# A change to a kernel

A Trainium2 kernel in raw Bass. Each change is traced through the code before it is run; then its result is given, and at the end why.

## The inputs

From the reference program:

~~~python
D_MODEL = 1024
BATCH = 1
SEQ = 256
DEPTH = 1
DEC_BATCH = 8
DEC_SEQ = 8
PAST_LEN = 2048
PAGE_SIZE = 128
D_CONV = D_MODEL // 2
CONV_WIDTH = 3
D_POOL = D_MODEL // 2
POOL_WINDOWS = (2, 4, 8, 16)
N_POOL_GROUPS = len(POOL_WINDOWS)
POOL_GROUP = D_POOL // N_POOL_GROUPS
POOL_HIST = max(POOL_WINDOWS) - 1
D_IN_PROJ = 3 * D_CONV + D_POOL + 2 * D_MODEL
SPLITS = [D_CONV, 2 * D_CONV, 3 * D_CONV, 3 * D_CONV + D_POOL, 3 * D_CONV + D_POOL + D_MODEL]
N_EXPERTS = 32
TOP_K = 4
D_EXPERT = D_MODEL
SWIGLU_LIMIT = 7.0
SWIGLU_ALPHA = 1.702
MOE_BLOCK = 128
LN_EPS = 1e-5
DEEPNORM_ALPHA = (2 * DEPTH) ** 0.25
DEEPNORM_BETA = (8 * DEPTH) ** -0.25
kernel_name = "hybrid_conv_pool_moe_decode_step"
_drawn_inputs = setup_inputs
def setup_inputs(seed: int = 0) -> dict:
    key = jax.random.key(seed)
    ks = jax.random.split(key, 26)
    def nrm(k, shape, scale):
        return jax.random.normal(k, shape, jnp.float32) * scale
    L, D, E, F = DEPTH, D_MODEL, N_EXPERTS, D_EXPERT
    return {
        "x_prompt": nrm(ks[0], (BATCH, SEQ, D), 1.0),
        "x_sample": nrm(ks[1], (DEC_BATCH, DEC_SEQ, D), 1.0),
        "c_prompt": nrm(ks[2], (BATCH, D), 1.0),
        "c_sample": nrm(ks[3], (DEC_BATCH, D), 1.0),
        "state_conv": nrm(ks[4], (L, DEC_BATCH, CONV_WIDTH - 1, D_CONV), 1.0),
        "state_pool": nrm(ks[5], (L, DEC_BATCH, POOL_HIST, D_POOL), 1.0),
        "w_ada": nrm(ks[6], (L, D, 6 * D), 0.5 * D ** -0.5),
        "b_ada": nrm(ks[7], (L, 6 * D), 0.02),
        "w_in": nrm(ks[8], (L, D, D_IN_PROJ), D ** -0.5),
        "conv_w": nrm(ks[9], (L, CONV_WIDTH, D_CONV), CONV_WIDTH ** -0.5),
        "w_out_a": nrm(ks[10], (L, D_CONV, D), D_CONV ** -0.5),
        "w_pool": nrm(ks[11], (L, N_POOL_GROUPS, POOL_GROUP, POOL_GROUP), POOL_GROUP ** -0.5),
        "ls_pool": 1.0 + nrm(ks[12], (L, D_POOL), 0.02),
        "w_out_b": nrm(ks[13], (L, D_POOL, D), D_POOL ** -0.5),
        "w_o": nrm(ks[14], (L, D, D), DEEPNORM_BETA * D ** -0.5),
        "ln1_g": 1.0 + nrm(ks[15], (L, D), 0.02),
        "ln1_b": nrm(ks[16], (L, D), 0.02),
        "w_router": nrm(ks[17], (L, D, E), D ** -0.5),
        "b_router": nrm(ks[18], (L, E), 0.01),
        "w_up": nrm(ks[19], (L, E, D, 2 * F), D ** -0.5),
        "b_up": nrm(ks[20], (L, E, 2 * F), 0.02),
        "w_down": nrm(ks[21], (L, E, F, D), DEEPNORM_BETA * F ** -0.5),
        "b_down": nrm(ks[22], (L, E, D), 0.02),
        "ln2_g": 1.0 + nrm(ks[23], (L, D), 0.02),
        "ln2_b": nrm(ks[24], (L, D), 0.02),
    }
def setup_inputs(seed=0):
    import zlib
    import numpy as np
    out = dict(_drawn_inputs(seed))
    spreads = {}
    factors = {'ls_pool': 33.834,
     'b_router': 26.016,
     'b_up': 26.596,
     'b_down': 42.538,
     'ln2_g': 24.454,
     'ln2_b': 23.958,
     'ln1_g': 2.679,
     'state_conv': 4.571,
     'ln1_b': 5.989}
    for name, (base, spread) in spreads.items():
        noise = np.random.default_rng([zlib.crc32(name.encode()), seed]).standard_normal(out[name].shape)
        drawn = base * np.exp(spread * noise) if base else spread * noise
        out[name] = __import__('jax').numpy.asarray(drawn.astype(out[name].dtype))
    for name, factor in factors.items():
        out[name] = (out[name] * factor).astype(out[name].dtype)
    return out
~~~

## The kernel

This version passes the check below. Parts that the changes do not touch are left out, as marked.

~~~python
from contextlib import ExitStack
import numpy as np
import concourse.bass as bass
from concourse import mybir
F32 = mybir.dt.float32
BF16 = mybir.dt.bfloat16
I32 = mybir.dt.int32
U32 = mybir.dt.uint32
ALU = mybir.AluOpType
ACT = mybir.ActivationFunctionType
AX_X = mybir.AxisListType.X
P = 128
D = 1024
DC = 512
KC = D // P
NP_TOK = 256
NSEQ, TSEQ = 8, 8
NS_TOK = NSEQ * TSEQ
NT = NP_TOK + NS_TOK
ROWS = (P, P, NS_TOK)
NC_ROWS = 1 + NSEQ
HIST_C, HIST_P = 2, 15
WINDOWS = (2, 4, 8, 16)
E = 32
TOPK = 4
SLOTS = 64
MAXR = -(-NT // SLOTS)
# ... lines 28 to 30 left out
ALPHA = 2.0 ** 0.25
C_ID, C_TRI, C_ONE, C_TRI1, C_IOTA, C_INV = 0, 128, 256, 384, 416, 736
C_SEL = C_INV + 4 * HIST_P
C_N = C_SEL + E
RING = 6
CH = 4096
EXPERT_CHUNKS = 6
FRONT_CHUNKS = 24
FRONT = (
    ["c_T", "chan_T"] + ["ada0", "mod_T"] + [f"x_T{k}" for k in range(KC)] + ["conv_hist_T", "pool_hist_T"]
    + [f"proj{m}" for m in (4, 5, 6, 7, 8, 9, 10, 11, 0, 1, 2, 3, 12, 13, 14, 15)]
    + [f"proj{m}" for m in range(16, 32)]
# ... lines 43 to 50 stand in the diff
PER_ROUND = [1, 1, 1, 1, 2, 1, 3, 2]
def front_place(name):
    n = FRONT.index(name)
    return n % 8, n // 8
def front_uses(bank):
    return len([n for n in range(len(FRONT)) if n % 8 == bank])
def program(nc, a, o):
    ctx = ExitStack()
    with ctx:
        def sb(name, shape, dt=F32):
            return ctx.enter_context(nc.sbuf_tensor(name, shape, dt))
        def sem(name):
            return ctx.enter_context(nc.semaphore(name))
        ring = sb("ring", [P, RING, CH])
        front = sb("front", [P, 18720])
        hx = sb("hx", [P, 3, D])
        tail_rows = sb("tail_rows", [P, 4 * D])
        const = sb("const", [P, C_N])
        small = sb("small", [P, 700])
        table = sb("table", [1, 192], I32)
        top_index = sb("top_index", [P, 3, 8], U32)
        mod_rows = nc.dram_tensor("mod_rows", [NC_ROWS, 6 * D], F32)
        bank = [ctx.enter_context(nc.psum_tensor(f"bank{b}", [P, 512], F32)) for b in range(8)]
        def region(t, at, *shape):
            n = int(np.prod(shape))
            v = t[:, at:at + n]
            if len(shape) == 2:
                return v.rearrange("p (a b) -> p a b", a=shape[0])
            if len(shape) == 3:
                return v.rearrange("p (a b c) -> p a b c", a=shape[0], b=shape[1])
            return v
        ident = const[:, C_ID:C_ID + P]
# ... lines 83 to 97 left out
        yg_T = region(front, 10852, 4, NT)
        ga_T = region(front, 12132, KC, NT)
        gb_T = region(front, 14692, KC, NT)
        sum_p = region(front, 17252, 2, HIST_P + NP_TOK)
        sum_s = region(front, 17800, 2, NSEQ, HIST_P + TSEQ)
        keep_s = region(front, 18168, 4, NSEQ, HIST_C)
        keep_ps = region(front, 18232, 4, NSEQ, HIST_P)
        c_rows = region(front, 12132, D)
        chan_rows = region(front, 13156, P)
        conv_hist = region(front, 10852, DC)
        pool_hist = region(front, 11364, DC)
        mod = region(tail_rows, 0, 3, 512)
        b_ada_rows = region(tail_rows, 1536, 3, 512)
        sg_c = region(small, 0, KC, NC_ROWS)
        sc_T = region(small, 72, KC, NC_ROWS)
        chan = region(small, 144, 16)
# ... lines 114 to 119 stand in the diff
        S_gate = region(front, 6664, 3, P)
        x_rows = region(front, 7048, 512)
        up_sel = region(front, 7560, SLOTS // 2).bitcast(BF16)
        glu = region(front, 8292, 2, 256)
        lin = region(front, 8804, 2, 256)
        sig = region(front, 9316, 2, 256)
        act_rows = region(front, 9828, 512)
        act_T = region(front, 10340, 4, P)
        x_T = region(front, 10852, 4, P)
        P_gate = region(front, 11364, NT)
# ... lines 130 to 135 stand in the diff
        mod_T = region(front, 17252 - 0, 4, P)
        stats = region(front, 17252, 12)
        aggr = region(front, 17264, 2)
# ... lines 139 to 144 stand in the diff
        mask = region(front, 17416, 3, E)
        eq = region(front, 17512, 3, E)
        gate = region(front, 17608, 3, E)
        gsum = region(front, 17704, 3)
        rank = region(front, 17707, 3, E)
# ... lines 150 to 154 left out
        bank_full = [sem(f"bank_full{b}") for b in range(8)]
        bank_free = [sem(f"bank_free{b}") for b in range(8)]
        chunk_landed = [sem(f"chunk_landed{s}") for s in range(RING)]
        chunk_used = [sem(f"chunk_used{s}") for s in range(RING)]
        const_landed = sem("const_landed")
        rows_landed = sem("rows_landed")
        x_landed = sem("x_landed")
        hist_landed = sem("hist_landed")
        bada_landed = sem("bada_landed")
# ... lines 164 to 169 left out
        out_stored = sem("out_stored")
# ... lines 171 to 173 left out
        diff_ready = sem("diff_ready")
        conv_ready = sem("conv_ready")
        v_ready = sem("v_ready")
        keep_ready = sem("keep_ready")
# ... lines 178 to 183 stand in the diff
        passed_ready = sem("passed_ready")
        table_ready = sem("table_ready")
        parts_step = sem("parts_step")
        b_up_ready = sem("b_up_ready")
# ... lines 188 to 201 left out
        y_ready = sem("y_ready")
        block = ctx.enter_context(nc.Block())
        def front_slot(n):
            return n % RING
        def expert_slot(c):
            return (c + 2) % RING
        def landed_before(s):
            return len([n for n in range(FRONT_CHUNKS) if n % RING == s])
        def last_result(n):
            if n in (3, 15, 19):
# ... lines 212 to 218 stand in the diff
            if last_result(n) is None:
                s = n % RING
                eng.wait_ge(chunk_used[s], len([m for m in range(n + 1) if m % RING == s and last_result(m) is None]))
            else:
# ... lines 223 to 225 left out
        IN_CHUNK, OUTA_CHUNK, OUTB_CHUNK, O_CHUNK = 4, 20, 21, 22
        def wait_full(eng, name):
            b, n = front_place(name)
            eng.wait_ge(bank_full[b], n + 1)
            return bank[b]
        def wait_read(eng, name):
            b, n = front_place(name)
            eng.wait_ge(bank_free[b], n + 1)
        @block.sync
        def _(sp):
            w_ada = a["w_ada"][0].rearrange("(k p) n -> p k n", p=P)
            w_in = a["w_in"][0].rearrange("(k p) n -> p k n", p=P)
            def front_chunk(n, src, shape):
                s = front_slot(n)
                if n >= RING:
# ... lines 241 to 251 stand in the diff
                                w_ada[:, 2 * i:2 * i + 2, third * 2048:(third + 1) * 2048], (2, 2048))
            front_chunk(OUTA_CHUNK, a["w_out_a"][0].rearrange("(k p) n -> p k n", p=P), (4, D))
            front_chunk(OUTB_CHUNK, a["w_out_b"][0].rearrange("(k p) n -> p k n", p=P), (4, D))
            for i in range(2):
                front_chunk(O_CHUNK + i, a["w_o"][0, i * 512:(i + 1) * 512, :].rearrange("(k p) n -> p k n", p=P),
                            (4, D))
            wait_chunk_read(sp, 18)
            wait_chunk_read(sp, 19)
            sp.wait_ge(mod_stored, 16 * 12)
            sp.dma_start(ring[:, 0, 0:3 * D], mod_rows[0, 2 * D:5 * D].partition_broadcast(P)).then_inc(norm1_landed, 16)
            sp.dma_start(ring[:, 0, 3 * D:], a["ln1_g"][0].partition_broadcast(P)).then_inc(norm1_landed, 16)
            for s in range(NSEQ):
                sp.dma_start(ring[TSEQ * s:TSEQ * (s + 1), 1, 0:3 * D],
                             mod_rows[1 + s, 2 * D:5 * D].partition_broadcast(TSEQ)).then_inc(norm1_landed, 16)
            sp.dma_start(ring[:, 1, 3 * D:], a["ln1_b"][0].partition_broadcast(P)).then_inc(norm1_landed, 16)
            def expert_chunk(c, e):
                s = expert_slot(c)
                if c < 4:
                    j, half = divmod(c, 2)
                    for g in range(2):
                        src = a["w_up"][0][:, half * 512:(half + 1) * 512, g * D + j * 512:g * D + (j + 1) * 512]
                        sp.dma_start(ring[:, s, g * 2048:(g + 1) * 2048].rearrange("p (k m) -> p k m", k=4),
                                     src.rearrange("e (k p) m -> p e k m", p=P)[:, e]).then_inc(chunk_landed[s], 16)
                else:
                    src = a["w_down"][0][:, (c - 4) * 512:(c - 3) * 512, :].rearrange("e (k p) m -> p e k m", p=P)
                    sp.dma_start(ring[:, s, :].rearrange("p (k m) -> p k m", k=4), src[:, e]).then_inc(chunk_landed[s], 16)
            for c in range(EXPERT_CHUNKS):
                if expert_slot(c) < 2:
                    sp.wait_ge(v_ready, 3)
                else:
                    wait_chunk_read(sp, 18 + expert_slot(c))
                expert_chunk(c, 0)
            sp.wait_ge(table_ready, 1)
            ends_with = {1: B_UP[0], 3: B_UP[1], 5: B_DOWN}
            with sp.Fori(1, E) as e:
                rounds_done = sp.value_load(table[0:1, bass.ds(e + 127, 1)], min_val=1, max_val=52)
                for c in range(EXPERT_CHUNKS):
                    if c in ends_with:
                        b = ends_with[c]
                        sp.wait_ge(bank_full[b], rounds_done + front_uses(b))
                    else:
                        s = expert_slot(c)
                        sp.wait_ge(chunk_used[s], rounds_done + used_before(s))
# ... lines 295 to 312 stand in the diff
            rows = ((o["conv_p"][0, 0], 2, 0), (o["conv_s"][0].rearrange("s t d -> (s t) d"), 16, 1),
                    (o["pool_p"][0, 0], 15, 2), (o["pool_s"][0].rearrange("s t d -> (s t) d"), 120, 3))
            for dst, n, i in rows:
                pool.dma_start(dst, state_rows[0:n, i, :]).then_inc(out_stored, 16)
            for n in range(3):
                wait_read(pool, f"ada{n}")
                for q in range(4):
                    pool.dma_start(mod_rows[:, n * 2048 + q * 512:n * 2048 + (q + 1) * 512],
                                   mod[32 * q:32 * q + NC_ROWS, n, :]).then_inc(mod_stored, 16)
            wait_full(pool, "pool3")
            pool.dma_start(w_router, a["w_router"][0].rearrange("(k p) e -> p k e", p=P)).then_inc(router_landed, 16)
            pool.dma_start(b_router, a["b_router"][0].partition_broadcast(P)).then_inc(router_landed, 16)
            pool.wait_ge(mod_stored, 16 * 12)
            pool.dma_start(tail_rows[:, 0:D], mod_rows[0, 5 * D:].partition_broadcast(P)).then_inc(tail_landed, 16)
            for s in range(NSEQ):
                pool.dma_start(tail_rows[TSEQ * s:TSEQ * (s + 1), D:2 * D],
                               mod_rows[1 + s, 5 * D:].partition_broadcast(TSEQ)).then_inc(tail_landed, 16)
            pool.dma_start(tail_rows[:, 2 * D:3 * D], a["ln2_g"][0].partition_broadcast(P)).then_inc(tail_landed, 16)
            pool.dma_start(tail_rows[:, 3 * D:], a["ln2_b"][0].partition_broadcast(P)).then_inc(tail_landed, 16)
            wait_full(pool, "state_ps")
            pool.wait_ge(conv_ready, 4)
            for q in range(3):
                pool.dma_start(b_up_rows[32 * q:32 * q + E, :], a["b_up"][0]).then_inc(bias_landed, 16)
            done = [0]
            def part(ins):
                done[0] += 1
                ins.then_inc(parts_step, 1)
                pool.wait_ge(parts_step, done[0])
            part(pool.memset(b_up_parts, 0.0))
            pool.wait_ge(bias_landed, 48)
            for q in range(3):
                rows, parts = b_up_rows[32 * q:32 * q + E, :], b_up_parts[32 * q:32 * q + E, :]
                for i in range(q):
                    part(pool.tensor_copy(parts, rows))
                    part(pool.tensor_tensor(rows, rows, parts, ALU.subtract))
                part(pool.tensor_copy(parts, rows))
# ... lines 349 to 358 stand in the diff
            mm = nc.tensor.matmul
            def take(name):
                b, n = front_place(name)
                if n:
                    pe.wait_ge(bank_free[b], n)
                return bank[b]
            def done(name, ins):
                ins.then_inc(bank_full[front_place(name)[0]], 1)
            def chunk(n):
                s = front_slot(n)
                pe.wait_ge(chunk_landed[s], 16 * (n // RING + 1))
                return ring[:, s, :]
            pe.wait_ge(const_landed, 16)
            pe.wait_ge(rows_landed, 64)
            ps = take("c_T")
            for k in range(KC):
# ... lines 375 to 379 left out
            def ada(third):
                ps = take(f"ada{third}")
                for i in range(4):
# ... lines 383 to 388 left out
                    if i < 3:
                        last.then_inc(chunk_used[front_slot(ADA_CHUNK[third] + i)], 1)
# ... lines 391 to 398 left out
            pe.wait_ge(x_landed, 32)
# ... lines 400 to 405 left out
            pe.wait_ge(hist_landed, 32)
# ... lines 407 to 433 left out
            for name, r, piece in pieces:
# ... lines 435 to 437 left out
                done(name, last)
# ... lines 439 to 442 left out
            for m in range(8):
                ps = take(f"out_a{m}")
                for k in range(4):
                    last = mm(ps[:, 0:NT], w[:, k, m * P:(m + 1) * P], y_in_T[:, k, :], start=k == 0, stop=k == 3)
                done(f"out_a{m}", last)
            for g in range(4):
                wait_read(pe, f"pool{g}")
            w = chunk(OUTB_CHUNK).rearrange("p (k m) -> p k m", k=4)
            for m in range(8):
                ps = take(f"out_b{m}")
                for k in range(4):
# ... lines 454 to 487 stand in the diff
                for i in range(t + 1):
                    lhs = tri if i == t else ones
                    last = mm(ps[0:ROWS[t], t * E:(t + 1) * E], lhs[0:ROWS[i], 0:ROWS[t]], mask[0:ROWS[i], i, :],
                              start=i == 0, stop=i == t)
            done("rank", last)
            ps = take("counts")
            for t in range(3):
                last = mm(ps[0:E, 0:1], mask[0:ROWS[t], t, :], ones[0:ROWS[t], 0:1], start=t == 0, stop=t == 2)
            done("counts", last)
            pe.wait_ge(rounds_ready, 1)
            ps = take("bounds")
            done("bounds", mm(ps[0:E, 0:1], tri_incl[0:E, :], rounds[0:E, :], start=True, stop=True))
            pe.wait_ge(passed_ready, 1)
            ps = take("table")
            mm(ps[0:1, 0:NROUND], ones[0:E, 0:1], passed[0:E, :], start=True, stop=True)
            mm(ps[0:1, NROUND:2 * NROUND], rounds[0:E, :], passed[0:E, :], start=True, stop=True)
# ... lines 504 to 510 left out
            def gather(n, x_rows_read=None):
# ... lines 512 to 518 left out
                last.then_inc(bank_full[B_X], 1)
            def x_transposes(n, xT_read=None):
# ... lines 521 to 525 left out
                last.then_inc(bank_full[B_XT], 1)
            def combine(n, pieces):
                for i in pieces:
# ... lines 529 to 532 left out
                    pe.wait_ge(bank_free[b], front_uses(b) + PER_ROUND[b] * n + COMBINE_BANKS[:i].count(b))
# ... lines 534 to 540 left out
                    last.then_inc(bank_full[b], 1)
            pe.wait_ge(table_ready, 1)
            G = pe.value_load(table[0:1, 159:160], min_val=1, max_val=52)
            gather(0)
            x_transposes(0)
            pe.wait_ge(b_up_ready, 1)
            with pe.Fori(0, G) as g:
                e = pe.value_load(table[0:1, bass.ds(g, 1)], min_val=0, max_val=E - 1)
                for j in range(2):
                    b = B_UP[j]
                    pe.wait_ge(bank_free[b], g + front_uses(b))
                    if j == 0:
                        pe.wait_ge(sel_ready, g + 1)
                    for h in range(2):
                        at = j * 512 + h * 256
# ... lines 556 to 559 left out
                    for k in range(KC):
# ... lines 561 to 567 left out
                        if k == 3:
                            last.then_inc(chunk_used[s], 1)
                    last.then_inc(bank_full[b], 1)
# ... lines 571 to 576 left out
                last.then_inc(bank_full[B_T], 1)
# ... lines 578 to 584 left out
                last.then_inc(bank_full[B_T], 1)
                for k in range(KC):
# ... lines 587 to 593 left out
                    if k == 3:
                        last.then_inc(chunk_used[s], 1)
                last.then_inc(bank_full[B_DOWN], 1)
            combine(G, range(5))
        @block.scalar
        def _(act):
            AF = nc.scalar.activation
            def free(name, ins):
                ins.then_inc(bank_free[front_place(name)[0]], 1)
            ps = wait_full(act, "c_T")
            AF(sg_c, ps[:, 0:KC * NC_ROWS].rearrange("p (k b) -> p k b", k=KC), ACT.Sigmoid).then_inc(c_sig_ready, 1)
            for m in (4, 5, 6, 7):
                ps = wait_full(act, f"proj{m}")
                free(f"proj{m}", AF(c_T[:, m - 4, :], ps[:, 0:NT], ACT.Copy))
            for m in range(4):
                ps = wait_full(act, f"proj{m}")
                free(f"proj{m}", AF(b_T[:, m, :], ps[:, 0:NT], ACT.Copy))
            for m in range(16, 32):
                ps = wait_full(act, f"proj{m}")
                dst = ga_T if m < 24 else gb_T
                free(f"proj{m}", AF(dst[:, (m - 16) % 8, :], ps[:, 0:NT], ACT.Sigmoid))
# ... lines 615 to 629 stand in the diff
                act.wait_ge(bank_full[B_X], front_uses(B_X) + n + 1)
                AF(x_rows[:, :], bank[B_X][:, :], ACT.Copy).then_inc(x_rows_ready, 1)
            def xT_copy(n):
                act.wait_ge(bank_full[B_XT], front_uses(B_XT) + n + 1)
                AF(x_T[:, :, :], bank[B_XT][:, :].rearrange("p (q s) -> p q s", q=4), ACT.Copy).then_inc(xT_ready, 1)
            act.wait_ge(table_ready, 1)
            G = act.value_load(table[0:1, 159:160], min_val=1, max_val=52)
            x_copy(0)
            xT_copy(0)
            with act.Fori(0, G) as g:
                for j in range(2):
                    act.wait_ge(glu_ready, 2 * g + j + 1)
                    AF(sig[:, j, :], glu[:, j, :], ACT.Sigmoid, scale=SWISH).then_inc(sig_ready, 1)
                x_copy(g + 1)
                act.wait_ge(bank_full[B_T], front_uses(B_T) + 2 * g + 1)
                AF(act_T[:, :, :], bank[B_T][:, :].rearrange("p (q s) -> p q s", q=4), ACT.Copy).then_inc(actT_ready, 1)
                xT_copy(g + 1)
                act.wait_ge(bank_full[B_T], front_uses(B_T) + 2 * g + 2)
                AF(P_gate[0:SLOTS, :], bank[B_T][0:SLOTS, 0:NT], ACT.Copy).then_inc(Pg_ready, 1)
# ... lines 649 to 656 stand in the diff
            steps = [0]
            origin = [0]
            step_sem = [dve_step]
            def step(ins):
                steps[0] += 1
                ins.then_inc(step_sem[0], 1)
                dve.wait_ge(step_sem[0], origin[0] + steps[0])
            def signal(ins, sem, value):
                ins.then_inc(sem, 1)
                dve.wait_ge(sem, value)
            def free(name, ins):
                b, n = front_place(name)
                signal(ins, bank_free[b], n + 1)
            TS, TT, STT = v.tensor_scalar, v.tensor_tensor, v.scalar_tensor_tensor
# ... lines 671 to 678 left out
            dve.wait_ge(bada_landed, 64)
            def ada(third):
                ps = wait_full(dve, f"ada{third}")
                for q in range(4):
                    r = slice(32 * q, 32 * q + NC_ROWS)
                    ins = TT(mod[r, third, :], ps[r, :], b_ada_rows[r, third, :], ALU.add)
# ... lines 685 to 731 left out
            for b in range(4):
# ... lines 733 to 737 left out
                for j in (1, 2):
                    step(STT(yp, z_p[:, b, j:j + NP_TOK], tap(j), yp, ALU.mult, ALU.add))
                    step(STT(ys, z_s[:, b, :, j:j + TSEQ], tap(j), ys, ALU.mult, ALU.add))
                signal(TT(y_in_T[:, b, :], y_in_T[:, b, :], b_T[:, b, :], ALU.mult), conv_ready, b + 1)
            for g in range(4):
                ps = wait_full(dve, f"pool{g}")
                free(f"pool{g}", TS(yg_T[:, g, :], ps[:, 0:NT], chan[:, 12 + g:13 + g], None, ALU.mult))
            ada(1)
            ada(2)
            for m in range(KC):
                ps = wait_full(dve, f"out_a{m}")
                wait_read(dve, f"proj{16 + m}")
                free(f"out_a{m}", TT(ga_T[:, m, :], ga_T[:, m, :], ps[:, 0:NT], ALU.mult))
            for m in range(KC):
                ps = wait_full(dve, f"out_b{m}")
                wait_read(dve, f"proj{24 + m}")
                step(TT(gb_T[:, m, :], gb_T[:, m, :], ps[:, 0:NT], ALU.mult))
# ... lines 755 to 761 stand in the diff
                step(v.bn_aggr(aggr[0:r, :], stats[0:r, :]))
                normed[0] += 1
# ... lines 764 to 801 stand in the diff
            by_e = lambda t: t.to_broadcast([P, 3, E])
            experts = iota[:, 0:E].unsqueeze(1).to_broadcast([P, 3, E])
            signal(TT(eq, L, by_e(top[:, :, 0:1]), ALU.subtract), logit_ready, 1)
            step(TT(mask, experts, by_e(top_f[:, :, 0:1]), ALU.is_equal))
            dve.wait_ge(exp_ready, 1)
            for k in range(1, TOPK):
                step(TT(eq, experts, by_e(top_f[:, :, k:k + 1]), ALU.is_equal))
                ins = TT(mask, mask, eq, ALU.add)
                step(ins) if k < TOPK - 1 else signal(ins, mask_ready, 1)
            step(TT(gate, gate, mask, ALU.mult))
            step(v.reduce_sum(gsum, gate, AX_X))
            step(v.reciprocal(gsum, gsum))
            signal(TT(gate, gate, by_e(gsum.unsqueeze(2)), ALU.mult), softmax_ready, 1)
            ps = wait_full(dve, "rank")
            step(v.memset(rank, -1.0))
            for t in range(3):
                r = ROWS[t]
                ins = STT(rank[0:r, t, :], ps[0:r, t * E:(t + 1) * E], 1.0, mask[0:r, t, :], ALU.add, ALU.mult)
# ... lines 820 to 822 left out
            ps = wait_full(dve, "counts")
            free("counts", v.tensor_copy(count[0:E, :], ps[0:E, 0:1]))
            step(TS(rounds[0:E, :], count[0:E, :], float(SLOTS), 1.0, ALU.is_gt, ALU.add))
            for i in range(2, MAXR):
                ins = STT(rounds[0:E, :], count[0:E, :], float(i * SLOTS), rounds[0:E, :], ALU.is_gt, ALU.add)
                step(ins) if i < MAXR - 1 else signal(ins, rounds_ready, 1)
            ps = wait_full(dve, "bounds")
            free("bounds", v.tensor_copy(bound[0:E, :], ps[0:E, 0:1]))
            signal(TS(passed[0:E, :], iota[0:E, 0:NROUND], bound[0:E, :], None, ALU.is_ge), passed_ready, 1)
            ps = wait_full(dve, "table")
# ... lines 833 to 835 left out
            free("table", v.tensor_copy(table[0:1, 2 * NROUND:2 * NROUND + E], ps[0:1, 2 * NROUND:2 * NROUND + E]))
# ... lines 837 to 839 left out
            ps = wait_full(dve, "gate_T")
            free("gate_T", v.tensor_copy(P_gate[0:E, :], ps[0:E, 0:NT]))
# ... lines 842 to 845 left out
            G = dve.value_load(table[0:1, 159:160], min_val=1, max_val=52)
# ... lines 847 to 854 left out
            def add_up(n):
                used = {6: 0, 7: 0}
                for i, b in enumerate(COMBINE_BANKS):
                    used[b] += 1
                    value = front_uses(b) + PER_ROUND[b] * n + used[b]
                    dve.wait_ge(bank_full[b], value)
                    signal(TT(Y[:, i, :], Y[:, i, :], bank[b][:, :], ALU.add), bank_free[b], value)
# ... lines 862 to 867 left out
            with dve.Fori(0, G) as g:
                steps[0] = 0
                origin[0] = g * PER_LOOP + before
                e = dve.value_load(table[0:1, bass.ds(g + 1, 1)], min_val=0, max_val=E - 1)
                base = dve.value_load(table[0:1, bass.ds(g + NROUND + 1, 1)], min_val=0, max_val=(MAXR - 1) * SLOTS)
                dve.wait_ge(bank_full[B_X], g + front_uses(B_X) + 1)
                one_hots(g + 1, e, base)
                for j in range(2):
                    b = B_UP[j]
                    dve.wait_ge(bank_full[b], g + front_uses(b) + 1)
                    signal(TS(glu[:, j, :], bank[b][:, 0:256], LIMIT, None, ALU.min), glu_ready, 2 * g + j + 1)
                    signal(TS(lin[:, j, :], bank[b][:, 256:512], -LIMIT, LIMIT, ALU.max, ALU.min), bank_free[b],
                           g + front_uses(b) + 1)
                    step(STT(lin[:, j, :], lin[:, j, :], 1.0, glu[:, j, :], ALU.add, ALU.mult))
                    dve.wait_ge(sig_ready, 2 * g + j + 1)
                    signal(TT(act_rows[:, j * 256:(j + 1) * 256], lin[:, j, :], sig[:, j, :], ALU.mult), act_ready, 2 * g + j + 1)
                select_bias(g + 1, e)
                add_up(g)
# ... lines 886 to 904 stand in the diff
OUTPUTS = {"y_p": (1, NP_TOK, D), "y_s": (NSEQ, TSEQ, D), "conv_p": (1, 1, HIST_C, DC), "pool_p": (1, 1, HIST_P, DC),
           "conv_s": (1, NSEQ, HIST_C, DC), "pool_s": (1, NSEQ, HIST_P, DC)}
def constants():
    c = np.zeros((P, C_N), np.float32)
# ... lines 909 to 911 left out
    c[:, C_TRI1:C_TRI1 + E] = np.triu(np.ones((P, E)))
    c[:, C_IOTA:C_IOTA + NT] = np.arange(NT)
    for g, w in enumerate(WINDOWS):
        c[:, C_INV + g * HIST_P:C_INV + (g + 1) * HIST_P] = 1.0 / np.minimum(w, np.arange(HIST_P) + 1)
    for q in range(3):
        c[32 * q:32 * q + E, C_SEL:C_SEL + E] = np.eye(E)
# ... lines 918 to 929 left out
~~~

## The check

Each version is built for the chip and then run in the instruction-level simulator with its race detector on. The run must end, and the outputs must be finite and agree with the reference within bounds. A version can fail by a data race, a semaphore race, a deadlock, NaN or inf, wrong values, a read of memory that it has not written, or a refusal by the build. The simulator fills memory that was never written with NaN and refuses most reads of bytes that still belong to an earlier tile.

## Change 1, to the kernel above

~~~diff
--- before.py
+++ after.py
@@ -43,8 +43,8 @@
     + [f"pool{g}" for g in range(4)]
     + ["state_cp", "state_cs", "state_pp", "state_ps"] + ["ada1", "ada2"]
     + [f"out_a{m}" for m in range(8)] + [f"out_b{m}" for m in range(8)]
-    + [f"o{t}{h}" for t in range(3) for h in range(2)]
-    + [f"v_T{k}" for k in range(KC)] + ["logits", "rank", "counts", "bounds", "table", "gate_T"]
+    + ["o00", "o01", "o10", "o11", "v_T00", "v_T01", "o2", "logits0", "v_T10", "v_T11", "logits1", "v_T20", "v_T21",
+       "logits2", "rank", "counts", "bounds", "table", "gate_T"]
 )
 B_UP, B_X, B_DOWN, B_T, B_XT, B_C = (0, 1), 2, 3, 4, 5, (6, 7)
 COMBINE_BANKS = (6, 7, 6, 7, 6)
@@ -114,6 +114,7 @@
         state_rows = region(front, 0, 4, DC)
         V = region(front, 0, 3, D)
         b_up_rows = region(front, 3072, 2 * D)
+        norm1_rows = region(front, 3072, 2, D)
         b_up_parts = region(front, 5120, D).bitcast(BF16)
         v_T = region(front, 8292, KC, NT)
         S = region(front, 6472, 3, SLOTS)
@@ -130,6 +131,7 @@
         O_rows = region(front, 11684, 2, 512)
         Y = region(front, 14692, 5, 512)
         y2_rows = region(front, 12708, 512)
+        Y_2 = region(front, 13220, 512)
         w_pool = region(small, 160, 4, P)
         w_router = region(small, 160, KC, E)
         b_router = region(small, 672 - 256, E)
@@ -139,6 +141,7 @@
         rstd = region(front, 17266, 1)
         ln_rows = region(front, 10852, D)
         rstd2 = region(front, 17267, 1)
+        shift = region(front, 17268, 1)
         L = region(front, 17272, 3, E)
         top = region(front, 17368, 3, 8)
         top_f = region(front, 17392, 3, 8)
@@ -178,6 +181,12 @@
         logit_ready = sem("logit_ready")
         var_ready = sem("var_ready")
         sqrt_ready = sem("sqrt_ready")
+        rstd_ready = sem("rstd_ready")
+        row_normed = sem("row_normed")
+        o2_moved = sem("o2_moved")
+        norm1_again = sem("norm1_again")
+        h_step = sem("h_step")
+        h_ready = sem("h_ready")
         exp_ready = sem("exp_ready")
         mask_ready = sem("mask_ready")
         rounds_ready = sem("rounds_ready")
@@ -212,7 +221,7 @@
                 return f"ada{(3, 15, 19).index(n)}"
             if 4 <= n < 12:
                 return f"proj{4 * IN_ORDER[n - 4] + 3}"
-            return {20: "out_a7", 21: "out_b7", 23: "o21"}.get(n)
+            return {20: "out_a7", 21: "out_b7", 23: "o2"}.get(n)
         def used_before(s):
             return len([n for n in range(FRONT_CHUNKS) if n % RING == s and last_result(n) is None])
         def wait_chunk_read(eng, n):
@@ -241,11 +250,26 @@
                     wait_chunk_read(sp, n - RING)
                 dst = ring[:, s, :].rearrange("p (a b) -> p a b", a=shape[0])
                 sp.dma_start(dst, src).then_inc(chunk_landed[s], 16)
+            sp.dma_start(const[:, :], a["const"]).then_inc(const_landed, 16)
+            sp.dma_start(c_rows[0:1, :], a["c_prompt"]).then_inc(rows_landed, 16)
+            sp.dma_start(c_rows[1:NC_ROWS, :], a["c_sample"]).then_inc(rows_landed, 16)
+            sp.dma_start(chan_rows[0:12, :], a["conv_w"][0].rearrange("j (b i) -> (j b) i", i=P)).then_inc(rows_landed, 16)
+            sp.dma_start(chan_rows[12:16, :], a["ls_pool"][0].rearrange("(b i) -> b i", i=P)).then_inc(rows_landed, 16)
             for i in range(4):
                 front_chunk(ADA_CHUNK[0] + i, w_ada[:, 2 * i:2 * i + 2, 0:2048], (2, 2048))
+                if i == 0:
+                    for q in range(4):
+                        src = a["b_ada"][0].rearrange("(n q m) -> n q m", n=3, q=4)[:, q, :]
+                        sp.dma_start(b_ada_rows[32 * q:32 * q + NC_ROWS, :, :], src.partition_broadcast(NC_ROWS)).then_inc(bada_landed, 16)
+                if i == 1:
+                    sp.dma_start(hx[:, 0:2, :], a["x_prompt"][0].rearrange("(t p) d -> p t d", p=P)).then_inc(x_landed, 16)
+                    sp.dma_start(hx[0:NS_TOK, 2, :], a["x_sample"].rearrange("s t d -> (s t) d")).then_inc(x_landed, 16)
             for i in range(8):
                 m = IN_ORDER[i]
                 front_chunk(IN_CHUNK + i, w_in[:, :, m * 512:(m + 1) * 512], (8, 512))
+                if i == 1:
+                    sp.dma_start(conv_hist[0:NSEQ * HIST_C, :], a["state_conv"][0].rearrange("s t d -> (s t) d")).then_inc(hist_landed, 16)
+                    sp.dma_start(pool_hist[0:NSEQ * HIST_P, :], a["state_pool"][0].rearrange("s t d -> (s t) d")).then_inc(hist_landed, 16)
             for third in (1, 2):
                 for i in range(4):
                     front_chunk(ADA_CHUNK[third] + i,
@@ -295,18 +319,6 @@
                     expert_chunk(c, e)
         @block.gpsimd
         def _(pool):
-            pool.dma_start(const[:, :], a["const"]).then_inc(const_landed, 16)
-            pool.dma_start(c_rows[0:1, :], a["c_prompt"]).then_inc(rows_landed, 16)
-            pool.dma_start(c_rows[1:NC_ROWS, :], a["c_sample"]).then_inc(rows_landed, 16)
-            pool.dma_start(chan_rows[0:12, :], a["conv_w"][0].rearrange("j (b i) -> (j b) i", i=P)).then_inc(rows_landed, 16)
-            pool.dma_start(chan_rows[12:16, :], a["ls_pool"][0].rearrange("(b i) -> b i", i=P)).then_inc(rows_landed, 16)
-            for q in range(4):
-                src = a["b_ada"][0].rearrange("(n q m) -> n q m", n=3, q=4)[:, q, :]
-                pool.dma_start(b_ada_rows[32 * q:32 * q + NC_ROWS, :, :], src.partition_broadcast(NC_ROWS)).then_inc(bada_landed, 16)
-            pool.dma_start(hx[:, 0:2, :], a["x_prompt"][0].rearrange("(t p) d -> p t d", p=P)).then_inc(x_landed, 16)
-            pool.dma_start(hx[0:NS_TOK, 2, :], a["x_sample"].rearrange("s t d -> (s t) d")).then_inc(x_landed, 16)
-            pool.dma_start(conv_hist[0:NSEQ * HIST_C, :], a["state_conv"][0].rearrange("s t d -> (s t) d")).then_inc(hist_landed, 16)
-            pool.dma_start(pool_hist[0:NSEQ * HIST_P, :], a["state_pool"][0].rearrange("s t d -> (s t) d")).then_inc(hist_landed, 16)
             pool.dma_start(w_pool, a["w_pool"][0].rearrange("g c d -> c g d")).then_inc(pool_w_landed, 16)
             for name in ("state_cp", "state_cs", "state_pp", "state_ps"):
                 wait_read(pool, name)
@@ -349,10 +361,30 @@
             pool.memset(b_up_rows[0:1, 0:1], 0.0).then_inc(b_up_ready, 1)
             pool.wait_ge(O_cleared, 1)
             pool.dma_start(O_rows[0:E, :, :], a["b_down"][0].rearrange("e (h m) -> e h m", h=2)).then_inc(b_down_landed, 16)
+            pool.wait_ge(b_up_ready, 1)
+            pool.dma_start(norm1_rows[:, 0, :], a["ln1_g"][0].partition_broadcast(P)).then_inc(norm1_again, 16)
+            pool.dma_start(norm1_rows[:, 1, :], a["ln1_b"][0].partition_broadcast(P)).then_inc(norm1_again, 16)
+            pool.wait_ge(norm1_again, 32)
+            for t in range(3):
+                r = ROWS[t]
+                row = hx[0:r, t, :]
+                pool.wait_ge(v_ready, t + 1)
+                pool.tensor_tensor(row, row, norm1_rows[0:r, 0, :], ALU.mult).then_inc(h_step, 1)
+                pool.wait_ge(h_step, 2 * t + 1)
+                pool.tensor_tensor(row, row, norm1_rows[0:r, 1, :], ALU.add).then_inc(h_step, 1)
+                pool.wait_ge(h_step, 2 * t + 2)
+                pool.tensor_scalar(row, row, ALPHA, 1.0, ALU.mult, ALU.mult).then_inc(h_ready, 1)
             outs = (o["y_p"][0, 0:P], o["y_p"][0, P:2 * P], o["y_s"].rearrange("s t d -> (s t) d"))
-            for t in range(3):
-                pool.wait_ge(y_ready, t + 1)
-                pool.dma_start(outs[t], V[0:ROWS[t], t, :]).then_inc(out_stored, 16)
+            for t in range(2):
+                row = V[:, t, :]
+                pool.wait_ge(row_normed, 4 + t)
+                pool.tensor_tensor(row, row, tail_rows[:, 2 * D:3 * D], ALU.mult).then_inc(h_step, 1)
+                pool.wait_ge(h_step, 7 + 2 * t)
+                pool.tensor_tensor(row, row, tail_rows[:, 3 * D:], ALU.add).then_inc(h_step, 1)
+                pool.wait_ge(h_step, 8 + 2 * t)
+                pool.dma_start(outs[t], row).then_inc(out_stored, 16)
+            pool.wait_ge(y_ready, 1)
+            pool.dma_start(outs[2], V[0:NS_TOK, 2, :]).then_inc(out_stored, 16)
             pool.wait_ge(out_stored, 16 * 7)
         @block.tensor
         def _(pe):
@@ -454,34 +486,46 @@
                     last = mm(ps[:, 0:NT], w[:, k, m * P:(m + 1) * P], yg_T[:, k, :], start=k == 0, stop=k == 3)
                 done(f"out_b{m}", last)
             wo = [chunk(O_CHUNK + i).rearrange("p (k m) -> p k m", k=4) for i in range(2)]
-            for t in range(3):
-                r = ROWS[t]
+            for t in range(2):
                 for h in range(2):
                     ps = take(f"o{t}{h}")
                     for k in range(KC):
                         if t == 0 and h == 0:
                             wait_read(pe, f"out_b{k}")
-                        last = mm(ps[0:r, :], ga_T[:, k, t * P:t * P + r], wo[k // 4][:, k % 4, h * 512:(h + 1) * 512],
+                        last = mm(ps[:, :], ga_T[:, k, t * P:(t + 1) * P], wo[k // 4][:, k % 4, h * 512:(h + 1) * 512],
                                   start=k == 0, stop=k == KC - 1)
-                        if k == 3 and t == 2 and h == 1:
-                            last.then_inc(chunk_used[front_slot(O_CHUNK)], 1)
                     done(f"o{t}{h}", last)
-            pe.wait_ge(v_ready, 3)
+            def v_transposes(t):
+                pe.wait_ge(v_ready, t + 1)
+                r = ROWS[t]
+                for half in range(2):
+                    ps = take(f"v_T{t}{half}")
+                    for i in range(4):
+                        k = 4 * half + i
+                        last = nc.tensor.transpose(ps[:, i * P:i * P + r], V[0:r, t, k * P:(k + 1) * P], ident[0:r, 0:r])
+                    done(f"v_T{t}{half}", last)
+            def logits(t):
+                ps = take(f"logits{t}")
+                for k in range(KC):
+                    if k % 4 == 0:
+                        wait_read(pe, f"v_T{t}{k // 4}")
+                    last = mm(ps[0:ROWS[t], 0:E], v_T[:, k, t * P:t * P + ROWS[t]], w_router[:, k, :],
+                              start=k == 0, stop=k == KC - 1)
+                done(f"logits{t}", last)
+            v_transposes(0)
+            ps = take("o2")
             for k in range(KC):
-                ps = take(f"v_T{k}")
-                for t in range(3):
-                    r = ROWS[t]
-                    last = nc.tensor.transpose(ps[:, t * P:t * P + r], V[0:r, t, k * P:(k + 1) * P], ident[0:r, 0:r])
-                done(f"v_T{k}", last)
+                for h in range(2):
+                    last = mm(ps[64 * h:64 * h + 64, :], ga_T[:, k, 2 * P:NT], wo[k // 4][:, k % 4, h * 512:(h + 1) * 512],
+                              start=k == 0, stop=k == KC - 1)
+                if k == 3:
+                    last.then_inc(chunk_used[front_slot(O_CHUNK)], 1)
+            done("o2", last)
             pe.wait_ge(router_landed, 32)
-            for k in range(KC):
-                wait_read(pe, f"v_T{k}")
-            ps = take("logits")
-            for t in range(3):
-                for k in range(KC):
-                    last = mm(ps[0:ROWS[t], t * E:(t + 1) * E], v_T[:, k, t * P:t * P + ROWS[t]], w_router[:, k, :],
-                              start=k == 0, stop=k == KC - 1)
-            done("logits", last)
+            logits(0)
+            for t in (1, 2):
+                v_transposes(t)
+                logits(t)
             pe.wait_ge(mask_ready, 1)
             ps = take("rank")
             for t in range(3):
@@ -615,15 +659,26 @@
             for i, (name, r) in enumerate((("state_cp", 2), ("state_cs", 16), ("state_pp", 15), ("state_ps", 120))):
                 ps = wait_full(act, name)
                 free(name, AF(state_rows[0:r, i, :], ps[0:r, :], ACT.Copy))
-            def root(n):
+            def root(n, row):
                 r = ROWS[n % 3]
                 act.wait_ge(var_ready, n + 1)
                 AF(rstd[0:r, :], aggr[0:r, 1:2], ACT.Sqrt).then_inc(sqrt_ready, 1)
-            for n in range(3):
-                root(n)
-            for k in range(KC):
-                ps = wait_full(act, f"v_T{k}")
-                free(f"v_T{k}", AF(v_T[:, k, :], ps[:, 0:NT], ACT.Copy))
+                act.wait_ge(rstd_ready, n + 1)
+                AF(row, row, ACT.Identity, bias=shift[0:r, :], scale=rstd[0:r, :]).then_inc(row_normed, 1)
+            def vT_copy(t):
+                r = ROWS[t]
+                for half in range(2):
+                    ps = wait_full(act, f"v_T{t}{half}")[:, :].rearrange("p (k t) -> p k t", k=4)
+                    free(f"v_T{t}{half}", AF(v_T[:, 4 * half:4 * half + 4, t * P:t * P + r], ps[:, :, 0:r], ACT.Copy))
+            root(0, hx[:, 0, :])
+            root(1, hx[:, 1, :])
+            vT_copy(0)
+            ps = wait_full(act, "o2")
+            act.wait_ge(row_normed, 2)
+            AF(ln_rows[0:NS_TOK, 512:], ps[64:P, :], ACT.Copy).then_inc(o2_moved, 1)
+            root(2, hx[0:NS_TOK, 2, :])
+            vT_copy(1)
+            vT_copy(2)
             act.wait_ge(logit_ready, 1)
             AF(gate[:, :, :], eq[:, :, :], ACT.Exp).then_inc(exp_ready, 1)
             def x_copy(n):
@@ -649,8 +704,10 @@
                 act.wait_ge(bank_full[B_DOWN], g + front_uses(B_DOWN) + 1)
                 for h in range(2):
                     AF(O_rows[0:SLOTS, h, :], bank[B_DOWN][64 * h:64 * h + 64, :], ACT.Copy).then_inc(O_ready, 1)
-            for n in range(3, 6):
-                root(n)
+            act.wait_ge(bank_full[COMBINE_BANKS[4]], front_uses(6) + 3 * (G + 1))
+            AF(y2_rows[0:NS_TOK, :], bank[6][64:P, :], ACT.Copy).then_inc(o2_moved, 1)
+            for t in range(3):
+                root(3 + t, V[0:ROWS[t], t, :])
         @block.vector
         def _(dve):
             v = nc.vector
@@ -755,7 +812,7 @@
                 free(f"out_b{m}", TT(ga_T[:, m, :], ga_T[:, m, :], gb_T[:, m, :], ALU.add))
             step(v.memset(Y, 0.0))
             normed = [0]
-            def normalise(dst, row, gain, offset, last):
+            def normalise(row):
                 r = row.shape[0]
                 step(v.bn_stats(stats[0:r, 0:6], row[:, 0:512]))
                 step(v.bn_stats(stats[0:r, 6:12], row[:, 512:]))
@@ -764,38 +821,45 @@
                 signal(TS(aggr[0:r, 1:2], aggr[0:r, 1:2], EPS, None, ALU.add), var_ready, normed[0])
                 dve.wait_ge(sqrt_ready, normed[0])
                 step(v.reciprocal(rstd[0:r, :], rstd[0:r, :]))
-                step(TT(rstd2[0:r, :], rstd[0:r, :], rstd[0:r, :], ALU.mult))
-                step(TT(rstd2[0:r, :], rstd2[0:r, :], aggr[0:r, 1:2], ALU.mult))
+                step(STT(rstd2[0:r, :], rstd[0:r, :], rstd[0:r, :], aggr[0:r, 1:2], ALU.mult, ALU.mult))
                 step(TS(rstd2[0:r, :], rstd2[0:r, :], -0.5, 1.5, ALU.mult, ALU.add))
                 step(TT(rstd[0:r, :], rstd[0:r, :], rstd2[0:r, :], ALU.mult))
-                step(TS(row, row, aggr[0:r, 0:1], rstd[0:r, :], ALU.subtract, ALU.mult))
-                step(TT(row, row, gain, ALU.mult))
-                last(TT(dst, row, offset, ALU.add))
+                signal(STT(shift[0:r, :], aggr[0:r, 0:1], -1.0, rstd[0:r, :], ALU.mult, ALU.mult), rstd_ready, normed[0])
             dve.wait_ge(norm1_landed, 16 * (3 + NSEQ))
+            for i, r in ((0, P), (1, NS_TOK)):
+                vec = ring[0:r, i, 0:3 * D].rearrange("p (i d) -> p i d", i=3)
+                tmp = ln_rows[0:r, :]
+                step(STT(tmp, vec[:, 2, :], 1.0, ring[0:r, 1, 3 * D:], ALU.add, ALU.mult))
+                step(TT(vec[:, 1, :], vec[:, 1, :], tmp, ALU.add))
+                step(STT(vec[:, 2, :], vec[:, 2, :], 1.0, ring[0:r, 0, 3 * D:], ALU.add, ALU.mult))
             dve.wait_ge(out_stored, 64)
             for t in range(3):
                 r = ROWS[t]
                 vec = ring[0:r, 0 if t < 2 else 1, 0:3 * D].rearrange("p (i d) -> p i d", i=3)
                 row = ln_rows[0:r, :]
-                for h in range(2):
-                    ps = wait_full(dve, f"o{t}{h}")
-                    free(f"o{t}{h}", TT(row[:, h * 512:(h + 1) * 512], ps[0:r, :], vec[:, 0, h * 512:(h + 1) * 512], ALU.mult))
-                step(STT(row, hx[0:r, t, :], ALPHA, row, ALU.mult, ALU.add))
-                normalise(hx[0:r, t, :], row, ring[0:r, 0, 3 * D:], ring[0:r, 1, 3 * D:], step)
-                step(STT(V[0:r, t, :], vec[:, 2, :], 1.0, hx[0:r, t, :], ALU.add, ALU.mult))
+                if t < 2:
+                    for h in range(2):
+                        ps = wait_full(dve, f"o{t}{h}")
+                        free(f"o{t}{h}", TT(row[:, h * 512:(h + 1) * 512], ps[0:r, :], vec[:, 0, h * 512:(h + 1) * 512], ALU.mult))
+                else:
+                    dve.wait_ge(o2_moved, 1)
+                    ps = wait_full(dve, "o2")
+                    free("o2", TT(row[:, 0:512], ps[0:r, :], vec[:, 0, 0:512], ALU.mult))
+                    step(TT(row[:, 512:], row[:, 512:], vec[:, 0, 512:], ALU.mult))
+                step(STT(hx[0:r, t, :], hx[0:r, t, :], ALPHA, row, ALU.mult, ALU.add))
+                normalise(hx[0:r, t, :])
+                dve.wait_ge(row_normed, t + 1)
+                step(TT(V[0:r, t, :], hx[0:r, t, :], vec[:, 2, :], ALU.mult))
                 signal(TT(V[0:r, t, :], V[0:r, t, :], vec[:, 1, :], ALU.add), v_ready, t + 1)
             signal(v.memset(O_rows, 0.0), O_cleared, 1)
             dve.wait_ge(router_landed, 32)
             step(v.memset(L, 0.0))
             step(v.memset(top, 0.0))
             step(v.memset(top_f, 0.0))
-            ps = wait_full(dve, "logits")
             for t in range(3):
                 r = ROWS[t]
-                ins = TT(L[0:r, t, :], ps[0:r, t * E:(t + 1) * E], b_router[0:r, :], ALU.add)
-                step(ins) if t < 2 else free("logits", ins)
-            for t in range(3):
-                r = ROWS[t]
+                ps = wait_full(dve, f"logits{t}")
+                free(f"logits{t}", TT(L[0:r, t, :], ps[0:r, 0:E], b_router[0:r, :], ALU.add))
                 step(v.max(top[0:r, t, :], L[0:r, t, :]))
                 step(v.max_index(top_index[0:r, t, :], top[0:r, t, :], L[0:r, t, :]))
                 step(v.tensor_copy(top_f[0:r, t, :], top_index[0:r, t, :]))
@@ -886,19 +950,42 @@
                 dve.wait_ge(bank_full[B_T], g * 2 + front_uses(B_T) + 2)
                 gated(g + 1, e)
                 assert steps[0] == PER_LOOP
-            add_up(G)
             steps[0], origin[0], step_sem[0] = 0, 0, tail_step
             dve.wait_ge(tail_landed, 16 * (3 + NSEQ))
-            step(v.tensor_copy(y2_rows[0:NS_TOK, :], Y[64:P, 4, :]))
+            dve.wait_ge(h_ready, 3)
+            dve.wait_ge(bank_full[B_X], G + front_uses(B_X) + 1)
+            step(v.tensor_copy(Y_2[0:NS_TOK, :], Y[64:P, 4, :]))
+            gate2 = lambda t, h: tail_rows[0:ROWS[t], (0 if t < 2 else D) + h * 512:(0 if t < 2 else D) + (h + 1) * 512]
             for t in range(3):
                 r = ROWS[t]
-                row = V[0:r, t, :]
                 for h in range(2):
-                    f = Y[0:r, 2 * t + h, :] if t < 2 else (Y[0:r, 4, :], y2_rows[0:r, :])[h]
-                    at = (0 if t < 2 else D) + h * 512
-                    step(TT(row[:, h * 512:(h + 1) * 512], f, tail_rows[0:r, at:at + 512], ALU.mult))
-                step(STT(row, hx[0:r, t, :], ALPHA, row, ALU.mult, ALU.add))
-                normalise(row, row, tail_rows[0:r, 2 * D:3 * D], tail_rows[0:r, 3 * D:], lambda ins, t=t: signal(ins, y_ready, t + 1))
+                    f = Y[0:r, 2 * t + h, :] if t < 2 else (Y[0:r, 4, :], Y_2[0:r, :])[h]
+                    step(TT(V[0:r, t, h * 512:(h + 1) * 512], f, gate2(t, h), ALU.mult))
+                step(TT(V[0:r, t, :], V[0:r, t, :], hx[0:r, t, :], ALU.add))
+            used = {6: 0, 7: 0}
+            for t in range(3):
+                r = ROWS[t]
+                for h in range(2):
+                    i = 2 * t + h
+                    if i < 5:
+                        b = COMBINE_BANKS[i]
+                        used[b] += 1
+                        value = G * PER_ROUND[b] + (front_uses(b) + used[b])
+                        dve.wait_ge(bank_full[b], value)
+                        if i == 4:
+                            dve.wait_ge(o2_moved, 2)
+                        signal(TT(Y[0:r, i, :], bank[b][0:r, :], gate2(t, h), ALU.mult), bank_free[b], value)
+                        share = Y[0:r, i, :]
+                    else:
+                        step(TT(y2_rows[0:r, :], y2_rows[0:r, :], gate2(t, h), ALU.mult))
+                        share = y2_rows[0:r, :]
+                    half = V[0:r, t, h * 512:(h + 1) * 512]
+                    step(TT(half, half, share, ALU.add))
+                normalise(V[0:r, t, :])
+            r = ROWS[2]
+            dve.wait_ge(row_normed, 6)
+            step(TT(V[0:r, 2, :], V[0:r, 2, :], tail_rows[0:r, 2 * D:3 * D], ALU.mult))
+            signal(TT(V[0:r, 2, :], V[0:r, 2, :], tail_rows[0:r, 3 * D:], ALU.add), y_ready, 1)
 INPUTS = ["x_prompt", "x_sample", "c_prompt", "c_sample", "state_conv", "state_pool", "w_ada", "b_ada", "w_in",
           "conv_w", "w_out_a", "w_pool", "ls_pool", "w_out_b", "w_o", "ln1_g", "ln1_b", "w_router", "b_router",
           "w_up", "b_up", "w_down", "b_down", "ln2_g", "ln2_b"]
~~~

### Trace

1. The diff in order.
- `FRONT`: new tail of 19 names, which moves their banks.
- `norm1_rows` 3072..5120, `Y_2` 13220..13732, `shift` 17268.
- Six semaphores: `rstd_ready`, `row_normed`, `o2_moved`, `norm1_again`, `h_step`, `h_ready`.
- `last_result(23)` becomes `"o2"`.
- Input DMAs move from the gpsimd queue to the sync queue.
- gpsimd gains gain/offset work on `hx` and `V`.
- PE: `o2` holds both sample halves in one bank; transposes and logits go by row tile.
- ACT: `root` also applies the norm; two `o2_moved` copies.
- DVE: folded modulation vectors, shorter `normalise`, new tail with the last round added from PSUM.

2. Banks. 72 names precede `o00`. So o00..o11 take banks 0..3, v_T00 4, v_T01 5, o2 6, logits0 7, v_T10 0, v_T11 1, logits1 2, v_T20 3, v_T21 4, logits2 5, rank 6, counts 7, bounds 0, table 1, gate_T 2. That makes 91 names: `front_uses` is 12 for banks 0..2 and 11 for 3..7. PE issues these in that order for each bank.

3. Bank frees. v_T10 needs o00 freed (DVE), v_T20 needs o11 (DVE), v_T21 needs v_T00 (ACT), logits2 needs v_T01 (ACT), rank needs o2 (DVE), counts needs logits0 (DVE). Every name has exactly one `free`. gate_T moves from bank 3 to bank 2, which is `B_X`. Does gather(0) overwrite it before it is read? The body of `gather` and the first one-hot build are left out. The printed DVE `free("gate_T", ...)` waits for its own completion before any later DVE work, and printed later waits use `front_uses(b)`. No printed line shows a conflict.

4. Deadlock in the front. PE: o00..o11, `v_ready` 1, v_T0, o2, logits0, then `v_ready` 2. ACT: root 0, root 1, vT_copy(0), o2 copy, root 2. DVE: row 0, row 1, then `o2_moved` 1. Root 1 needs o10/o11, which are issued before v_T0. logits0 needs vT_copy(0), behind root 1, which needs only DVE row 1. o2 needs `bank_free[6]` from out_b6. There is no cycle.

5. Sync queue. `const`, the row DMAs, `b_ada` and `hx` come before any wait. The history DMAs follow chunk 5, and chunks 0..5 have n < RING, so no wait precedes them. The counts stay 16, 64, 64, 32 and 32. Each semaphore is awaited at its full total.

6. o2. Halves go to `ps[64 * h:64 * h + 64, :]`, each with `start=k == 0`. The Trainium skill's PSUM page says that a first matmul clears bits only on the quadrants written, so h=0 (partitions 0..63) and h=1 (64..127) do not disturb each other. `chunk_used` for chunk 22 is raised on the h=1 matmul of k=3, the last reader of `wo[0]`; PE completes matmuls in order.

7. `ln_rows[0:64, 512:]` is written by ACT. Can DVE row 1 still be reading it? ACT waits `row_normed` 2, hence `rstd_ready` 2, which follows the stepped `STT(hx..., ALPHA, row)`. DVE waits `o2_moved` 1 before touching bank 6, so the two engines do not read that bank together. Closed.

8. Folded vectors. `tmp` = (1+scale)·b, vec1 = shift + tmp, vec2 = (1+scale)·g. Then V = n·vec2 + vec1 equals (1+scale)(n·g+b)+shift. `tmp` overwrites part of `yg_T` (10852..12132), whose last readers, the out_b matmuls, were awaited by DVE through `wait_full`. V keeps its `out_stored` 64 wait. Ring slots 0 and 1 are reloaded only after `v_ready` 3. For the sample rows, gain and offset come from `ring[0:r, 0, 3 * D:]` and `ring[0:r, 1, 3 * D:]`, both landed under `norm1_landed` 176.

9. `normalise`. rstd2 = rstd·rstd·var, Newton step, shift = −mean·rstd; ACT forms rstd·x+shift. `shift` lies between `rstd2` (17267) and `L` (17272). In the front DVE waits `row_normed` t+1 before going on.

10. v_T is now written by ACT after `v_ready` 1 instead of 3. Its range is 8292..10852; printed work between those times touches V, hx, `ln_rows` from 10852 and b_up below 6144. No overlap. Columns t·128..t·128+r match the logits reads, and logits(t) waits both v_T halves.

11. gpsimd on `hx`. `norm1_rows` reuses `b_up_rows`; all reads of that are stepped by `part`, and gpsimd waits `b_up_ready` before the DMA. It waits `norm1_again` 32. For each t it waits `v_ready` t+1, which DVE raises after reading `hx` and after ACT's write. `h_step` waits are 1,2 / 3,4 / 5,6; `h_ready` reaches 3. The result is ALPHA·(n·g+b), SBUF only, legal for gpsimd. The work does not wait on the expert loop, and nothing before DVE's tail waits on it.

12. DVE tail overwrites V before the last combine. V's remaining readers are the gathers; the wait `G + front_uses(B_X) + 1` is the same target that ACT's `x_copy(G)` uses, the last gather. `hx` is ready by `h_ready` 3 and `tail_rows` by `tail_landed`. `Y_2` lies above `y2_rows` and below Y, in dead `ga_T` space.

13. Sum. V = Y·gate + ALPHA·h, then + bank·gate. Rounds 0..G−1 are in Y through the loop's `add_up(g)`; round G is taken from the banks. Values: bank 6 at 3G+11+1, +2, +3; bank 7 at 2G+11+1, +2. These equal `add_up(G)`'s. PE's last bank 6 piece waits for the i=2 free.

14. ACT waits bank 6 at 11+3(G+1) = 3G+14, the last piece, and copies partitions 64..127 to `y2_rows`. DVE waits `o2_moved` 2 before reading i=4. ACT touches bank 6 only then, and the earlier DVE read of i=2 was freed before the last matmul. No collision.

15. In the tail DVE does not wait `row_normed` between row tiles. Does row 1's `rstd`/`shift` work race with ACT's Identity on row 0? DVE writes `rstd` only after `sqrt_ready` 5, raised by the Sqrt that ACT queues behind that Identity; the `shift` write is later still. The skill calls the ScalarE queue strict FIFO. ACT's own Sqrt 5 overwrites `rstd` behind the Identity that reads it, a write after a read on one in-order engine. `aggr` is not read by Identity, and Sqrt 4's read closed with `sqrt_ready` 4. This is the thinnest ordering, but it holds if the detector follows the queue order.

16. Output. gpsimd waits `row_normed` 4 and 5; `tail_rows` is covered through DVE's `tail_landed`, `rstd_ready` and ACT. `h_step` goes 7,8 and 9,10, matching `7 + 2 * t` and `8 + 2 * t`. DVE finishes tile 2 after `row_normed` 6 and raises `y_ready` 1. `out_stored` totals 7·16. Each row has one finisher and both apply gain and offset.

17. Weighing. No fault is established. The riskiest access is ACT's Identity reading `rstd`/`shift` on row 0 of the tail beside row 1's writes, closed by `dve.wait_ge(sqrt_ready, normed[0])` together with ACT's FIFO order. A second residue is the unseen gather wait on bank 2. The forecast is a pass.

Verdict before the run: it passes the check (chance of passing: 77 in 100).

### Result

The version deadlocked.

~~~text
DeadlockException: Deadlock detected!
simulate(): machine quiescent with 28 timeline(s) still parked — deadlock:
  core 0 I-1282: parked on SemWait { wait: SyncWait { sync_type: semaphore, id: 114, ant_name: Some("bank_free6"), wait_mode: sem_ge_reg, wait_value: None, wait_reg: Some("PE_tmp_1279") }, receive_overhead_ns: 29 }
  core 0 I-1432: parked on SemWait { wait: SyncWait { sync_type: semaphore, id: 106, ant_name: Some("bank_full6"), wait_mode: sem_ge_reg, wait_value: None, wait_reg: Some("Activation_tmp_1429") }, receive_overhead_ns: 8 }
  core 0 I-2280: parked on SemWait { wait: SyncWait { sync_type: semaphore, id: 149, ant_name: Some("sqrt_ready"), wait_mode: sem_ge_imm, wait_value: Some(4), wait_reg: None }, receive_overhead_ns: 7 }
[cut]
~~~

## Trying a fix

The printed part of the cut message shows PE parked on `bank_free6`, ACT on `bank_full6`, and the engine waiting for `sqrt_ready` 4, which is DVE in the first tail `normalise`. ACT wants `bank_full6` at 11 + 3(G+1) = 3G+14, the i=4 piece. `combine(G, ...)` allows that piece at `bank_free6` = 3G+13. DVE has freed only i=0, giving 3G+12; i=2 is freed in row tile 1, after `normalise` of tile 0. That needs Sqrt 4 from `root(3, ...)`, queued behind ACT's wait. The added ACT wait before all three roots closes this cycle. A repair must issue roots 3 and 4 first and still copy before root 5, because DVE needs `o2_moved` 2 for tile 2. The front already has that order: roots 0 and 1 precede its `o2` copy.

~~~diff
--- before.py
+++ after.py
@@ -705,7 +705,8 @@
                 for h in range(2):
                     AF(O_rows[0:SLOTS, h, :], bank[B_DOWN][64 * h:64 * h + 64, :], ACT.Copy).then_inc(O_ready, 1)
-            act.wait_ge(bank_full[COMBINE_BANKS[4]], front_uses(6) + 3 * (G + 1))
-            AF(y2_rows[0:NS_TOK, :], bank[6][64:P, :], ACT.Copy).then_inc(o2_moved, 1)
             for t in range(3):
+                if t == 2:
+                    act.wait_ge(bank_full[COMBINE_BANKS[4]], front_uses(6) + 3 * (G + 1))
+                    AF(y2_rows[0:NS_TOK, :], bank[6][64:P, :], ACT.Copy).then_inc(o2_moved, 1)
                 root(3 + t, V[0:ROWS[t], t, :])
         @block.vector
~~~

Root 3 releases DVE to tile 1, whose i=2 read raises `bank_free6` to 3G+13. PE then issues i=4, and ACT copies after root 4, while DVE waits for `o2_moved` 2 before reading bank 6. No count or space changes. The remaining risk is a fault hidden by the deadlock: tile 1 rewrites `rstd` and `shift` with only ACT's queue order protecting tile 0's Identity. That ordering is plausible, so a pass is likelier than not. Chance of passing: 82 in 100.

The patched version failed with a data race.

~~~text
RaceCondition: Single-core race (core 0)
WRITE(front) without proper synchronization with prior op READ(front) which is Activation instruction #327, but this WRITE is only synchronized with Activation instructions through #326.
Prior Instruction I-1428 : ACT Activation wait:S[rstd_ready]>=4 out=[dt.float32@front_set:[[18720, 128], [1, 1024]]] in=[dt.float32@front_set:[[18720, 128], [1, 1024]], dt.float32@front_set+17268:[[18720, 128], [1, 1]], dt.float32@front_set+17266:[[18720, 128], [1, 1]], 0] func=ActivationFunctionType.Identity  update:S[row_normed]++1
Current Instruction I-1430 : ACT Activation wait:S[var_ready]>=5 out=[dt.float32@front_set+17266:[[18720, 128], [1, 1]]] in=[dt.float32@front_set+17265:[[18720, 128], [1, 1]], 0, 1, 0] func=ActivationFunctionType.Sqrt  update:S[sqrt_ready]++1
~~~

### A second try, on top of the first

The first fault is gone: the run now gets past `sqrt_ready` 4, and a race that the deadlock hid shows. I-1428 is ACT's Identity behind `rstd_ready` 4, in `root(3, ...)`. It reads `shift` at 17268 and `rstd` at 17266. I-1430 is the Sqrt behind `var_ready` 5, which overwrites 17266. Steps 15 and 17 trusted ACT's queue order there, but the detector counts ACT as synchronised only through #326, not the Identity #327. The front has DVE wait for `row_normed` t+1 before the next row; the new tail dropped that wait. DVE's later writes of `rstd` and `shift` come behind `sqrt_ready` 5, which that Sqrt raises. `root` must wait for its own Identity: one line there covers every row, and `sqrt_ready` carries the order to DVE.

~~~diff
--- before.py
+++ after.py
@@ -666,4 +666,5 @@
                 act.wait_ge(rstd_ready, n + 1)
                 AF(row, row, ACT.Identity, bias=shift[0:r, :], scale=rstd[0:r, :]).then_inc(row_normed, 1)
+                act.wait_ge(row_normed, n + 1)
             def vT_copy(t):
                 r = ROWS[t]
~~~

`row_normed` rises once per `root`, in order 1 to 6, so `n + 1` matches each call and depends on no later engine: no new cycle. The next Sqrt follows the finished Identity, as do DVE's writes of `rstd` and `shift` behind `sqrt_ready`. Each increment also follows the one before it, which suits gpsimd's waits for 4 and 5. What remains is a third fault later in the tail, such as gpsimd's work on `V` or the output values. Chance of passing: 86 in 100.

The patched version passed the check.

The patched version passed; it was not run on a chip. It cures both faults. "A repair must issue roots 3 and 4 first" is false: root 3 alone leads DVE to the i=2 free. "The new tail dropped that wait" is inexact: the change introduced `row_normed`, and DVE's tail omitted that wait between row tiles. "`root` must wait for its own Identity" is too strict: a DVE wait for that row's `row_normed` before the next `var_ready` signal, as in the front, gives the same order. The added line also makes `vT_copy` wait for the preceding Identity, and makes `act.wait_ge(row_normed, 2)` redundant.

## Why change 1 failed

The code decides the ring: each engine meets its waits in program order. Before the change `add_up(G)` freed the banks before any tail root, and ACT had no bank wait there. A chip would hang as well, because no semaphore in the ring can advance. The race has its own rule: queue order on ACT is not completion. Before, DVE itself read `rstd`, with `step` waits, before it signalled the next Sqrt.

The trace in hindsight. Step 14 has the right value and even notes that DVE frees i=2 before the last matmul. It tested only for a bank collision and never asked what DVE needs before that free. Step 4 searched for a cycle in the front alone, and step 13 checked wait values without the `normalise` between them.

Step 15 closed the reuse of `rstd` by ScalarE's strict FIFO, taken as completion order. The Trainium skill's page on ScalarE says that back-to-back ACTIVATEs overlap by about 93 ns, so the closure was too strong. Whether that overlap reaches the read of `rstd` on a chip is not shown here. Step 17 repeated the closure and so found no fault. Once the ring was opened, the run refused that reuse, and the patched version passed with a wait on `row_normed` after each Identity.

To carry over. When a tail interleaves PSUM evacuation with a per-row handshake between two engines, write each engine's waits in order and follow every awaited bank back through the free it needs. A wait for the last piece placed before the first row's handshake can close a ring. Where an engine's compute instruction overwrites bytes that its previous compute instruction reads, ask for a wait, direct or through another engine, that follows that instruction's completion, or an explicit drain, not for queue order.
